# Three modulated layers mixing tokens, with MLPs and a routed expert stage

A Trainium2 kernel in Tile, and a series of changes to it. Each change is traced through the code, then its result is given.

The kernel unrolls its printed loops in Python and carries 256 tokens (512 with the context in the first layer) through token mixing, MLPs and a routed expert stage. Many matrix products on the tensor engine use operands split into a high and a low float32r part and three matmuls into PSUM; the scalar and vector engines evacuate the results, and weights stream in by DMA. Tiles come from pools under tags such as `b4` with 21 slots, and `psum_tags` and `misc_tags` close one pool and open another between phases. Modulation vectors are computed block by block and kept as columns in `cfm` or as rows in `mods_dram`. The tile framework tracks each access in code order and generates the semaphores and slot releases that order the engines.

## The inputs

The reference program's inputs, by name, type and shape:

~~~text
x: float32 [1, 256, 1024]
c: float32 [1, 1024]
ctx: float32 [1, 256, 1024]
c_ctx: float32 [1024]
w_mod: float32 [2, 1024, 6144]
b_mod: float32 [2, 6144]
ln_g: float32 [2, 2, 1024]
ln_b: float32 [2, 2, 1024]
mlp_w1: float32 [2, 1024, 4096]
mlp_w2: float32 [2, 4096, 1024]
ev_w_in: float32 [1, 1024, 3104]
ev_ret_theta: float32 [1, 2, 4]
ev_gla_gk_w: float32 [1, 2, 16, 256]
ev_gla_gk_b: float32 [1, 2, 256]
ev_gla_norm_g: float32 [1, 128]
ev_w_out: float32 [1, 1024, 1024]
od_w_qkv: float32 [1, 1024, 1536]
od_sink: float32 [1, 16]
od_w_out: float32 [1, 1024, 1024]
c_2: float32 [1, 1024]
w_ada_2: float32 [1, 1024, 6144]
b_ada_2: float32 [1, 6144]
norm1_g_2: float32 [1, 1024]
norm2_g_2: float32 [1, 1024]
w_in_2: float32 [1, 1024, 4168]
lb_logits_2: float32 [2, 512]
rec_out_g_2: float32 [1, 512]
q_norm_g_2: float32 [1, 64]
k_norm_g_2: float32 [1, 64]
idx_k_norm_g_2: float32 [1, 64]
idx_k_norm_b_2: float32 [1, 64]
attn_out_g_2: float32 [1, 512]
rel_bias_2: float32 [32, 8]
w_out_2: float32 [1, 1024, 1024]
w_rg_2: float32 [1, 1024, 4]
b_rg_2: float32 [1, 4]
w_re_2: float32 [1, 1024, 16]
b_re_2: float32 [1, 16]
w1_2: float32 [1, 16, 1024, 512]
w3_2: float32 [1, 16, 1024, 512]
w2_2: float32 [1, 16, 512, 1024]
~~~

## The kernel

This version passes the check below. Parts that the changes do not touch are left out, as marked.

~~~python
import math
from contextlib import ExitStack
import numpy as np
import concourse.bass as bass
import concourse.tile as tile
from concourse import mybir
F32 = mybir.dt.float32
F32R = mybir.dt.float32r
BF = mybir.dt.bfloat16
I32 = mybir.dt.int32
AF = mybir.ActivationFunctionType
OP = mybir.AluOpType
AX = mybir.AxisListType
PS = bass.MemoryType.PSUM
DR = bass.MemoryType.DRAM
ALPHA = 4.0 ** 0.25
NEG = -1.0e30
BUCKET_FROM = (12, 16, 23, 32, 46, 64, 91)
def shape_constants():
    i = np.arange(128)
    f = np.float32
    c = {}
# ... lines 23 to 77 left out
    c["tie"] = np.broadcast_to(np.tile(4.0 - np.arange(4), 8)[None, :], (128, 32))
    return {k: np.ascontiguousarray(v, dtype=f) for k, v in c.items()}
CONSTS = shape_constants()
COFF = {}
# ... lines 82 to 85 left out
NCONST = _o
def const_array():
    return np.concatenate([CONSTS[k] for k in COFF], axis=1)
def emit(tc, I, out, taps=None, stop=None):
# ... lines 90 to 92 left out
    def nm(p):
        cnt[0] += 1
        return f"{p}{cnt[0]}"
    pe, ve, ac, po, sy = nc.tensor, nc.vector, nc.scalar, nc.gpsimd, nc.sync
    cp = st.enter_context(tc.tile_pool(name="const", bufs=1))
    wr = st.enter_context(tc.tile_pool(name="wraw", bufs=5))
    wh = st.enter_context(tc.tile_pool(name="whi", bufs=4))
    wl = st.enter_context(tc.tile_pool(name="wlo", bufs=4))
    ps_st = st.enter_context(ExitStack())
    psum = {}
    def psum_tags(**tags):
        ps_st.pop_all().close()
        psum["pool"] = ps_st.enter_context(tc.tile_pool(name=nm("psum"), bufs=1, space=PS))
        psum["tags"] = tags
    def pst(tag, shape=(128, 512)):
        return psum["pool"].tile(list(shape), F32, name=nm(tag + "_"), tag=tag, bufs=psum["tags"][tag])
    dp = st.enter_context(tc.tile_pool(name="dram", bufs=1, space=DR))
    ap_ = st.enter_context(tc.tile_pool(name="act", bufs=1))
    def tap(name, ap):
        if taps and name in taps:
            sy.dma_start(taps[name], ap)
    NB = {"b4": 21, "sm": 24}
    mi_st = st.enter_context(ExitStack())
    misc = {}
    def misc_tags(**tags):
        mi_st.pop_all().close()
        misc["pool"] = mi_st.enter_context(tc.tile_pool(name=nm("misc"), bufs=1))
        misc["tags"] = tags
    def mt(tag, shape=(128, 512), dt=F32):
        return misc["pool"].tile(list(shape), dt, name=nm(tag + "_"), tag=tag, bufs=misc["tags"][tag])
    def t2(dt=F32, shape=(128, 512)):
        return mt("t2", shape, dt)
    def e2(dt=F32, shape=(128, 512)):
        return mt("e2", shape, dt)
    def md():
        return mt("md", (128, 128))
    def t1(dt=F32, shape=(128, 256)):
        return mt("t1", shape, dt)
    misc_tags(t2=8, ro=4, md=6, e2=3, t1=8)
    def t4(dt=F32, shape=(128, 1024)):
        return ap_.tile(list(shape), dt, name=nm("t4_"), tag="b4", bufs=NB["b4"])
    def sm(shape=(128, 16), dt=F32):
        return ap_.tile(list(shape), dt, name=nm("sm_"), tag="sm", bufs=NB["sm"])
    def mmps(shape=(128, 512)):
        return pst("g", shape)
    def xps(shape=(128, 512)):
        return pst("x", shape)
    psum_tags(g=4, x=4)
    CT = {}
    def cload(names, eng=None):
        for n in names:
            o, w = COFF[n]
            CT[n] = cp.tile([128, w], F32, name="c_" + n)
            (eng or ac).dma_start(CT[n], I["consts"][:, o:o + w])
    def cload_into(t, names):
        o0 = COFF[names[0]][0]
        w = sum(COFF[n][1] for n in names)
        ac.dma_start(t[:, :w], I["consts"][:, o0:o0 + w])
        p = 0
        for n in names:
            CT[n] = t[:, p:p + COFF[n][1]]
            p += COFF[n][1]
# ... lines 155 to 157 left out
    eps6 = cp.tile([128, 1], F32, name="eps6")
    eps5 = cp.tile([128, 1], F32, name="eps5")
    one = cp.tile([128, 1], F32, name="one")
# ... lines 161 to 163 left out
    mhalf = cp.tile([128, 8], F32, name="mhalf")
    ve.memset(mhalf, -0.5)
    def rsqrt(o, i, eps, scale=None):
        if scale is None:
            ve.tensor_scalar(o, i, eps, None, op0=OP.add)
# ... lines 169 to 171 left out
    def act(o, i, fn, **k):
        return ac.activation(o, i, fn, **k)
    def split(src, hi, lo, heng=None, leng=None):
        if heng is ve:
            ve.tensor_copy(hi, src)
        else:
            act(hi, src, AF.Copy)
        (leng or ve).tensor_sub(lo, src, hi.bitcast(F32))
    def wload(src):
        k, f = src.shape[1], src.shape[2]
        r = wr.tile([128, 2048], F32, name=nm("wr_"), tag="wr")
        v = r[:, :k * f].rearrange("p (k f) -> p k f", k=k)
        sy.dma_start(v, src)
        return v
    def wsplit(v, pairs=False, lengs=(None,)):
        nk, f = v.shape[1], v.shape[2]
        per = min(nk, 1024 // f)
        o = []
        for p in range(0, nk, per):
            h = wh.tile([128, 1024], F32R, name=nm("wh_"), tag="wh")[:, :per * f].rearrange("p (k f) -> p k f", k=per)
            l = wl.tile([128, 1024], F32R, name=nm("wl_"), tag="wl")[:, :per * f].rearrange("p (k f) -> p k f", k=per)
            src = v[:, p:p + per]
            if pairs:
                for a in range(2):
                    split(src.rearrange("p k (a i d) -> p a k i d", a=2, i=4)[:, a],
                          h.rearrange("p k (i a d) -> p a k i d", a=2, i=4)[:, a],
                          l.rearrange("p k (i a d) -> p a k i d", a=2, i=4)[:, a])
            else:
                split(src, h, l, leng=lengs[p // per % len(lengs)])
            o += [(h[:, j], l[:, j]) for j in range(per)]
        return o
    def h4(dt=F32R):
        return ap_.tile([128, 1024], dt, name=nm("h4_"), tag="b4", bufs=NB["b4"])
    class Opnd:
# ... lines 206 to 211 left out
        def _v(self, t):
            return t.rearrange("p (k n) -> p k n", n=self.n)
        def pair(self, k):
            g, j = divmod(k, self.per)
            return self._v(self.hi[g])[:, j], self._v(self.lo[g])[:, j]
        def span(self, k, nk, c0, c1):
            g, j = divmod(k, self.per)
            return self._v(self.hi[g])[:, j:j + nk, c0:c1], self._v(self.lo[g])[:, j:j + nk, c0:c1]
        def __getitem__(self, k):
            return self.pair(k)
    def kview(w2d, k0, nk, c0, ncol):
        return w2d[k0 * 128:(k0 + nk) * 128, c0:c0 + ncol].rearrange("(k p) f -> p k f", p=128)
    def c128(c):
        return slice(c * 128, (c + 1) * 128)
    def mm3(ps, ah, al, bh, bl, start, stop):
        pe.matmul(ps, ah, bh, start=start, stop=False)
        pe.matmul(ps, ah, bl, start=False, stop=False)
        pe.matmul(ps, al, bh, start=False, stop=stop)
    def gemm_f(w2d, c0, ncol, aT, ntok, evac, pairs=False):
        nm_ = ncol // 128
        ps = [mmps((128, ntok)) for _ in range(nm_)]
# ... lines 233 to 242 left out
    def mm_t(ps, aT, tsl, k, w, start, stop, cs=slice(None)):
        ah, al = aT[k]
        pe.matmul(ps, ah[:, tsl], w[0][:, cs], start=start, stop=False)
        pe.matmul(ps, ah[:, tsl], w[1][:, cs], start=False, stop=False)
        pe.matmul(ps, al[:, tsl], w[0][:, cs], start=False, stop=stop)
    def gemm_t(w2d, c0, ncol, aT, toks, evac):
        ps = {t: mmps((128, ncol)) for t in toks}
        for half in range(2):
# ... lines 251 to 257 left out
    ac.dma_start(crow[0:8], I["c"].rearrange("b (k p) -> (b k) p", p=128))
    ac.dma_start(crow[8:16], I["c_ctx"].rearrange("(k p) -> k p", p=128))
    ac.dma_start(crow[16:24], I["c_2"].rearrange("b (k p) -> (b k) p", p=128))
    csil = t1()[:24, :128]
    act(csil, crow, AF.Silu)
    cps = xps((128, 24))
    pe.transpose(cps, csil, ident[:24, :24])
    cT1 = cp.tile([128, 8, 32], F32, name="cT1")
    cT2 = cp.tile([128, 8, 32], F32, name="cT2")
# ... lines 267 to 271 left out
    brA = cp.tile([96, 128], F32, name="brA")
    brB = cp.tile([48, 128], F32, name="brB")
    ac.dma_start(brA, I["b_mod"].rearrange("i (j p) -> (i j) p", p=128))
    ac.dma_start(brB, I["b_ada_2"].rearrange("i (j p) -> (i j) p", p=128))
    MOD = [(I["w_mod"][0], cT1, brA, 0, 2), (I["w_mod"][1], cT1, brA, 48, 2), (I["w_ada_2"][0], cT2, brB, 0, 1)]
    cfm = [cp.tile([128, n, 48], F32, name=f"cfm{i}") for i, (_, _, _, _, n) in enumerate(MOD)]
    mods_dram = [dp.tile([n, 6144], F32, name=f"mods{i}") for i, n in enumerate((2, 1, 1))]
    def mods_ev(i, blk):
        w2d, cT, br, j0, _ = MOD[i]
        nb = br.shape[0]
        ps = xps((128, 128))
        for a in range(4):
            j = j0 + blk * 4 + a
            pe.matmul(ps[32 * a:32 * a + 32, :], ident[:nb, j:j + 1].to_broadcast([nb, 32]), br, start=True, stop=False,
                      skip_group_check=True, tile_position=(0, 32 * a))
        for half in range(2):
            v = wload(kview(w2d, half * 4, 4, blk * 512, 512))
            for k in range(4):
                for a in range(4):
                    pe.matmul(ps[32 * a:32 * a + 32, :], cT[:, half * 4 + k, :], v[:, k, c128(a)], start=False,
                              stop=half == 1 and k == 3, skip_group_check=True, tile_position=(0, 32 * a))
        ev = md()
        act(ev, ps, AF.Copy)
        return ev
    def mods_col(i, blk, ev):
        p2 = xps((128, 128))
        pe.transpose(p2, ev, ident)
        n = MOD[i][4]
        ve.tensor_copy(cfm[i][:, :, blk * 4:blk * 4 + 4], p2.rearrange("p (a r) -> p r a", r=32)[:, :n])
    def mods(i, blk):
        mods_col(i, blk, mods_ev(i, blk))
    def mods_rows(i, blk, col=False):
        ev = mods_ev(i, blk)
        if col:
            mods_col(i, blk, ev)
        for r in range(2 if i == 0 else 1):
            po.dma_start(mods_dram[i][r, blk * 512:(blk + 1) * 512].rearrange("(a f) -> a f", a=4), ev[r:r + 97:32, :])
    def vec(i, v, r):
        return cfm[i][:, r, v * 8:v * 8 + 8]
    xin = []
    for s, nme in enumerate(("x", "ctx")):
        for a in range(2):
            t_ = t4()
            ac.dma_start(t_, I[nme][0, a * 128:(a + 1) * 128, :])
            xin.append(t_)
    def affine_split(ps, dst, k, nk, c0, n, sc, bi):
        h = t2()
        hv = h[:, :nk * n].rearrange("p (a b) -> p a b", a=nk)
        for j in range(nk):
            act(hv[:, j], ps[:, j], AF.Identity, scale=sc[:, k + j:k + j + 1], bias=bi[:, k + j:k + j + 1])
        hi, lo = dst.span(k, nk, c0, c0 + n)
        split(hv, hi, lo, heng=ve)
    def transpose_in(srcs, dst, c0, sc, bi, ks=range(0, 8, 2)):
        for k in ks:
            ps = xps((128, 2, 256))
            for j in range(2):
                for a in range(2):
                    pe.transpose(ps[:, j, a * 128:(a + 1) * 128], srcs[a][:, (k + j) * 128:(k + j + 1) * 128], ident)
            affine_split(ps, dst, k, 2, c0, 256, sc, bi)
    W = I["ev_w_in"][0]
    TOK = (0, 1, 2, 3)
    vb = {}
    s1 = cp.tile([128, 2, 8], F32, name="s1_0")
# ... lines 335 to 355 left out
    th = cp.tile([128, 8], F32, name="th")
    ac.dma_start(th, bass.AP(tensor=I["ev_ret_theta"].tensor, offset=I["ev_ret_theta"].offset, ap=[[0, 128], [1, 8]]))
    lg = cp.tile([128, 8], F32, name="lg")
# ... lines 359 to 372 left out
        def f(m, ps):
            if m % 2 == 0:
                big[0] = t4()
            d = big[0][:, (m % 2) * 512:(m % 2) * 512 + 512]
            if m < 2:
                dst_q[m] = d
                act(d, ps, AF.Copy, scale=sq)
            else:
                dst_k[m - 2] = d
                act(d, ps, AF.Copy, scale=sk)
# ... lines 383 to 385 left out
        def f(t, ps):
            if t % 2 == 0:
                big[0] = t4()
            dst[t] = big[0][:, (t % 2) * 512:(t % 2) * 512 + 512]
            act(dst[t], ps, AF.Copy)
        return f
    gate_dram = dp.tile([2, 512, 512], F32, name="gates")
    def ev_gate(i):
        def f(t, ps):
            g = e2()
            act(g, ps, AF.Tanh, scale=0.5)
            ve.scalar_tensor_tensor(g, g, 1.0, ps, op0=OP.add, op1=OP.mult)
            po.dma_start(gate_dram[i, t * 128:(t + 1) * 128, :], g)
        return f
# ... lines 400 to 470 left out
    ngr = cp.tile([128, 128], F32, name="ngr")
# ... lines 472 to 474 left out
    for blk in range(2):
        q, k = qb[blk], kb[blk]
        V = []
        for d in range(2):
            G = CT["gla_f" if d == 0 else "gla_b"]
# ... lines 480 to 484 left out
            for c in (2, 3, 0, 1):
                ps = xps()
                pe.matmul(ps[:, :384], la[c][:, d * 256 + blk * 128:d * 256 + blk * 128 + 128], G, start=True, stop=True)
                E = t2()
# ... lines 489 to 510 left out
            def m(o_, l_, r_, s_=True, e_=True):
                pe.matmul(o_, l_, r_, start=s_, stop=e_, skip_group_check=True)
# ... lines 513 to 551 left out
    def ret_decay(head):
        lf, lb = lg[:, head:head + 1], lg[:, 4 + head:5 + head]
        D = t4()
        DI, DX = D[:, 0:512], D[:, 512:1024]
# ... lines 556 to 563 left out
    def ret_scores(head):
        blk, hd = divmod(head, 2)
        pr = slice(64 * hd, 64 * hd + 64)
        DI, DX = dec[head]
        A = t4()
# ... lines 569 to 599 left out
    pcol = cp.tile([128, 2, 2, 2, 8], F32, name="pcol")
    ve.tensor_copy(pcol.rearrange("p g i j k -> p (g i j k)"), ps)
    def sc_bias(i, j, cs, cb, name, nrow=2):
        s_ = cp.tile([128, nrow, 8], F32, name=name + "s")
        b_ = cp.tile([128, nrow, 8], F32, name=name + "b")
        for r in range(nrow):
            ve.tensor_scalar_add(b_[:, r], cs[r], 1.0)
            ve.tensor_mul(s_[:, r], b_[:, r], pcol[:, 0, i, j])
            ve.tensor_mul(b_[:, r], b_[:, r], pcol[:, 1, i, j])
            ve.tensor_add(b_[:, r], b_[:, r], cb[r])
        return s_, b_
    s2, b2 = sc_bias(0, 0, [vec(0, 4, r) for r in range(2)], [vec(0, 3, r) for r in range(2)], "ln00")
    def brow1024(src_ap, eng=None):
        t_ = t4()
        (eng or po).dma_start(t_, bass.AP(tensor=src_ap.tensor, offset=src_ap.offset, ap=[[0, 128], [1, 1024]]))
        return t_
    def ln_stats(z, bs, hf):
        ve.bn_stats(bs[:, hf], z[:, hf * 512:(hf + 1) * 512])
    def ln_apply(z, bs):
        mv = sm((128, 4))
        ve.bn_aggr(mv[:, 0:2], bs)
        rsqrt(mv[:, 1:2], mv[:, 1:2], 1e-5)
        ve.tensor_scalar(mv[:, 2:3], mv[:, 0:1], mv[:, 1:2], -1.0, op0=OP.mult, op1=OP.mult)
        ve.tensor_scalar(z[:, 0:512], z[:, 0:512], mv[:, 0:1], mv[:, 1:2], op0=OP.subtract, op1=OP.mult)
        act(z[:, 512:1024], z[:, 512:1024], AF.Identity, scale=mv[:, 1:2], bias=mv[:, 2:3])
    def keep_x(z, rows, dst):
        xn = t4()
        po.tensor_tensor(xn, z, rows[0], op=OP.mult)
        po.tensor_tensor(xn, xn, rows[1], op=OP.add)
        po.dma_start(dst, xn)
    def tok_rows(d, t):
        return d[t * 128:(t + 1) * 128, :]
    def resid_half(ps, z, gate, cs, tmp):
        ve.tensor_mul(tmp, ps, gate[:, cs])
        ve.scalar_tensor_tensor(z[:, cs], z[:, cs], ALPHA, tmp, op0=OP.mult, op1=OP.add)
    HF = (slice(0, 512), slice(512, 1024))
    xcres = dp.tile([256, 1024], F32, name="xcres")
    xres = dp.tile([256, 1024], F32, name="xres")
    Wo = I["ev_w_out"][0]
    g1 = [brow1024(mods_dram[0][r, 2048:3072]) for r in range(2)]
    lnr = [brow1024(I["ln_g"][0, 0]), brow1024(I["ln_b"][0, 0])]
    z, bst = {}, {}
    for t in (2, 3, 0, 1):
# ... lines 643 to 645 left out
    h2T = Opnd(512)
    ps = {t: mmps() for t in (2, 3, 0, 1)}
    for half in (1, 0):
        w = wsplit(wload(kview(Wo, half * 4, 4, 0, 512)))
        for t in (2, 3, 0, 1):
            for k in range(4):
                mm_t(ps[t], yT, c128(t), half * 4 + k, w[k], half == 1 and k == 0, half == 0 and k == 3)
    for t in (2, 3, 0, 1):
        resid_half(ps[t], z[t], g1[t // 2], HF[0], e2())
# ... lines 655 to 659 left out
    for r in (1, 0):
        for t in (2 * r, 2 * r + 1):
            ps = mmps()
            for j, k in enumerate((4, 5, 6, 7, 0, 1, 2, 3)):
                mm_t(ps, yT, c128(t), k, w[k], j == 0, j == 7)
            resid_half(ps, z[t], g1[r], HF[1], e2())
            ln_stats(z[t], bst[t], 1)
            ln_apply(z[t], bst[t])
        transpose_in([z[2 * r], z[2 * r + 1]], h2T, 256 * r, s2[:, r], b2[:, r])
        for a in range(2):
            keep_x(z[2 * r + a], lnr, tok_rows(xcres if r else xres, a))
    for k in range(8):
        tap(f"h2h{k}", h2T[k][0].bitcast(F32))
        tap(f"h2l{k}", h2T[k][1].bitcast(F32))
    if stop == "l0a":
        st.close()
        return
    fills = [lambda b=b: mods(1, b) for b in (0, 2, 1, 3, 6, 8, 7, 9)]
    fills += [lambda b=b: mods_rows(1, b) for b in (4, 5, 10, 11)]
    fills += [lambda b=b: mods(2, b) for b in (0, 2, 1, 3)]
    fills += [lambda b=b: mods_rows(2, b) for b in (4, 5)]
    fills += [lambda b=b: mods_rows(2, b, True) for b in (6, 8, 7, 9)]
    fills += [lambda b=b: mods_rows(2, b) for b in (10, 11)]
    def fill():
        if fills:
            fills.pop(0)()
    def hidden(ps, hid, j, n):
        r, s = e2()[:, :n], e2()[:, :n]
        act(r, ps, AF.Relu)
        ve.tensor_mul(s, r, r)
        hi, lo = hid[j]
        split(s, hi, lo)
    W1, W2 = I["mlp_w1"][0], I["mlp_w2"][0]
    acc = {}
    def w1_unit(c, u):
        return wsplit(wload(kview(W1, 0, 8, c * 512 + u * 256, 256)))
    def w1_mm(ps, w, m, sl):
        ms = slice(m * 128, (m + 1) * 128)
        for k in range(8):
            ah, al = h2T[k]
            mm3(ps[:, sl], w[k][0][:, ms], w[k][1][:, ms], ah[:, sl], al[:, sl], k == 0, k == 7)
    def w2_mm(w, hid, t):
        ps = mmps()
        for k in range(4):
            mm_t(ps, hid, c128(t), k, w[k], k == 0, k == 3)
        return ps
    hids = [Opnd(512, nk=4)]
    w = [w1_unit(0, u) for u in range(2)]
    ps = [mmps() for _ in range(4)]
    for sl in (slice(256, 512), slice(0, 256)):
        for j in range(4):
# ... lines 711 to 713 left out
    for c in range(1, 9):
        if c < 8:
            hids.append(Opnd(512, nk=4))
        pw = []
        for u in range(2):
            if c < 8:
                w = w1_unit(c, u)
                for m in range(2):
                    ps = mmps()
                    w1_mm(ps, w, m, slice(0, 512))
                    hidden(ps, hids[c], 2 * u + m, 512)
                fill()
            w = wsplit(wload(kview(W2, (c - 1) * 4, 4, u * 512, 512)))
            if c == 8:
                pw.append(w)
                continue
            for t in range(4):
                ps = w2_mm(w, hids[c - 1], t)
                if c == 1 and u == 0:
                    acc[t] = t4()
                if c == 1:
                    act(acc[t][:, HF[u]], ps, AF.Copy)
                else:
                    ve.tensor_add(acc[t][:, HF[u]], ps, acc[t][:, HF[u]])
            fill()
        if c == 7:
            lnr = [brow1024(I["ln_g"][0, 1]), brow1024(I["ln_b"][0, 1])]
            g2 = [brow1024(mods_dram[0][r, 5120:6144]) for r in range(2)]
            for t in (2, 3, 0, 1):
                r = t // 2
                for cs in HF:
                    xr = t2()
                    po.dma_start(xr, tok_rows(xcres if r else xres, t % 2)[:, cs])
                    po.tensor_tensor(acc[t][:, cs], acc[t][:, cs], g2[r][:, cs], op=OP.mult)
                    ve.scalar_tensor_tensor(acc[t][:, cs], xr, ALPHA, acc[t][:, cs], op0=OP.mult, op1=OP.add)
    while fills:
        fill()
    s1_1, b1_1 = sc_bias(0, 1, [vec(1, 1, r) for r in range(2)], [vec(1, 0, r) for r in range(2)], "ln01")
    xres1 = dp.tile([256, 1024], F32, name="xres1")
    hT = Opnd(512)
    for r in (1, 0):
        for t in (2 * r, 2 * r + 1):
            bs = sm((128, 2, 6))
            for hf in range(2):
                ps = w2_mm(pw[hf], hids[7], t)
                tmp = e2()
                ve.tensor_mul(tmp, ps, g2[r][:, HF[hf]])
                ve.tensor_add(acc[t][:, HF[hf]], acc[t][:, HF[hf]], tmp)
                ln_stats(acc[t], bs, hf)
            ln_apply(acc[t], bs)
        transpose_in([acc[2 * r], acc[2 * r + 1]], hT, 256 * r, s1_1[:, r], b1_1[:, r])
    for a in range(2):
        keep_x(acc[a], lnr, tok_rows(xres1, a))
    for k in range(8):
        tap(f"hh{k}", hT[k][0].bitcast(F32))
        tap(f"hl{k}", hT[k][1].bitcast(F32))
    if stop == "l0":
        st.close()
        return
    identb = cp.tile([128, 128], BF, name="identb")
    ve.tensor_copy(identb, ident)
    cload_into(t4(), ["cosk", "sink", "perm", "wm"])
    wmb = cp.tile([128, 2, 128], BF, name="wmb")
    ve.tensor_copy(wmb.rearrange("p a b -> p (a b)"), CT["wm"])
    sinkr = cp.tile([128, 16], F32, name="sinkr")
    po.dma_start(sinkr, bass.AP(tensor=I["od_sink"].tensor, offset=I["od_sink"].offset, ap=[[0, 128], [1, 16]]))
    nsink = cp.tile([128, 16], F32, name="nsink")
    for cb in range(2):
        ve.tensor_scalar(nsink[:, cb * 8:cb * 8 + 8].rearrange("p (m h) -> p m h", h=2),
                         sinkr[:, cb * 8:cb * 8 + 8].rearrange("p (h m) -> p m h", h=2), -1.0, None, op0=OP.mult)
    W = I["od_w_qkv"][0]
# ... lines 785 to 830 left out
    T_ = [dict() for _ in pairs]
# ... lines 832 to 883 left out
    N_ = len(pairs)
# ... lines 885 to 902 left out
    W = I["od_w_out"][0]
    def od_out(cb, half):
        r = wr.tile([128, 2048], F32, name=nm("wr_"), tag="wr")
# ... lines 906 to 912 left out
    lnr = [brow1024(I["ln_g"][1, 0]), brow1024(I["ln_b"][1, 0])]
    s2, b2 = sc_bias(1, 0, [vec(1, 4, 0)], [vec(1, 3, 0)], "ln10", nrow=1)
    z, bst = {}, {}
    for t in range(2):
# ... lines 917 to 920 left out
    xres2 = dp.tile([256, 1024], F32, name="xres2")
    for cb in range(2):
        w = sum([wsplit(od_out(cb, half)) for half in range(2)], [])
        for t in range(2):
            ps = mmps()
            for k in range(8):
                mm_t(ps, aT, c128(t), k, w[k], k == 0, k == 7)
            resid_half(ps, z[t], g1, HF[cb], e2())
            ln_stats(z[t], bst[t], cb)
            if cb == 1:
                tap(f"z1_{t}", z[t])
                ln_apply(z[t], bst[t])
    transpose_in([z[0], z[1]], h2T, 0, s2[:, 0], b2[:, 0])
    for a in range(2):
        keep_x(z[a], lnr, tok_rows(xres2, a))
    W1, W2 = I["mlp_w1"][1], I["mlp_w2"][1]
    accp = {(t, hf): xps() for t in range(2) for hf in range(2)}
    hids = [None] * 8
    for c in range(9):
        pw = []
        for u in range(2):
            if c < 8:
# ... lines 943 to 945 left out
                for m in range(2):
                    ps = mmps((128, 256))
                    w1_mm(ps, w, m, slice(0, 256))
                    hidden(ps, hids[c], 2 * u + m, 256)
            if c:
                pw.append(wsplit(wload(kview(W2, (c - 1) * 4, 4, u * 512, 512))))
                if c == 8:
                    continue
                for t in range(2):
                    for k in range(4):
                        mm_t(accp[t, u], hids[c - 1], c128(t), k, pw[u][k], c == 1 and k == 0, False)
    for t in range(2):
        for hf in range(2):
            for k in range(4):
                mm_t(accp[t, hf], hids[7], c128(t), k, pw[hf][k], False, k == 3)
    n_row = t1()[:16, :128]
    ac.dma_start(n_row[0:8], I["norm1_g_2"].rearrange("i (k p) -> (i k) p", p=128))
    ac.dma_start(n_row[8:16], I["norm2_g_2"].rearrange("i (k p) -> (i k) p", p=128))
    ps = xps((128, 16))
    pe.transpose(ps, n_row, ident[:16, :16])
    ncol = cp.tile([128, 16], F32, name="ncol")
    ve.tensor_copy(ncol, ps)
    sB1 = cp.tile([128, 8], F32, name="sB1")
    sB2 = cp.tile([128, 8], F32, name="sB2")
    bB1, bB2 = vec(2, 0, 0), vec(2, 3, 0)
    ve.scalar_tensor_tensor(sB1, vec(2, 1, 0), 1.0, ncol[:, 0:8], op0=OP.add, op1=OP.mult)
    ve.scalar_tensor_tensor(sB2, vec(2, 4, 0), 1.0, ncol[:, 8:16], op0=OP.add, op1=OP.mult)
    g2 = brow1024(mods_dram[1][0, 5120:6144])
    lnr = [brow1024(I["ln_g"][1, 1]), brow1024(I["ln_b"][1, 1])]
    x2 = []
    xs = []
    def rms_rows(x, sq_to):
        ss = sm((128, 1))
        act(sq_to, x, AF.Square, accum_out=ss)
        rsqrt(ss, ss, 1e-6, 1.0 / 1024)
        return ss
    for a in range(2):
# ... lines 983 to 991 left out
        ve.tensor_add(zz, zz, lnr[1])
        x2.append(zz)
        w_ = t4()
        ss = rms_rows(zz, w_)
        ve.tensor_scalar(w_, zz, ss, None, op0=OP.mult)
        xs.append(w_)
    tap("x2", x2[0])
    hB = Opnd(256)
    transpose_in(xs, hB, 0, sB1, bB1)
    if stop == "l1":
        st.close()
        return
    misc_tags(t2=8, E=2, S=1, ro=2, md=10, t1=5)
    W = I["w_in_2"][0]
    lbr = [t2(), t2()]
    for r in range(2):
        ac.dma_start(lbr[r], bass.AP(tensor=I["lb_logits_2"].tensor, offset=I["lb_logits_2"].offset + r * 512,
                                     ap=[[0, 128], [1, 512]]))
    mxl = t2()
    ve.tensor_tensor(mxl, lbr[0], lbr[1], op=OP.max)
# ... lines 1012 to 1038 left out
    def ev_to(dst):
        return lambda t, ps: act(dst[:, t * 512:(t + 1) * 512], ps, AF.Copy)
    def ev_iq(m, ps):
        act(iqT[:, m * 256:(m + 1) * 256], ps, AF.Copy, scale=0.125)
    def ev_qk(dst, cc):
        def f(t, ps):
            sq = t2()
            act(sq, ps, AF.Square)
            ss = sm((128, 8))
            ve.tensor_reduce(ss, sq.rearrange("p (h d) -> p h d", h=8), axis=AX.X, op=OP.add)
            rsqrt(ss, ss, 1e-6, 1.0 / 64)
            ve.tensor_tensor(sq.rearrange("p (h d) -> p h d", h=8), ps.rearrange("p (h d) -> p h d", h=8),
                             ss[:, :, None].to_broadcast([128, 8, 64]), op=OP.mult)
            def turn():
                p2 = xps((128, 4, 128))
                for m in range(4):
                    pe.transpose(p2[:, m], sq[:, m * 128:(m + 1) * 128], ident)
                act(dst.rearrange("p (m n) -> p m n", m=4)[:, :, t * 128:(t + 1) * 128], p2, AF.Copy,
                    scale=colp[:, cc:cc + 1])
            later.append(turn)
        return f
    PROJ = [("t", 512, ev_rf), ("f", 0, ev_rq), ("t", 1536, ev_rg), ("t", 1024, ev_to(vv)),
# ... lines 1061 to 1101 left out
    colp = cp.tile([128, 8], F32, name="colp")
# ... lines 1103 to 1111 left out
    ocol = cp.tile([128, 8], F32, name="ocol")
# ... lines 1113 to 1165 left out
    rb = cp.tile([32, 8], F32, name="rb")
# ... lines 1167 to 1173 left out
    btab = dp.tile([8, 384], F32, name="btab")
    po.dma_start(btab, tb)
    psum_tags(g=2, c=1, s=1, x=2)
    O = [mt("ro") for _ in range(2)]
    U = [dict() for _ in range(8)]
    def h_decay(u):
        h, t = divmod(u, 2)
        D = U[u]
# ... lines 1182 to 1185 left out
        E = mt("E", (128, 8, 128))
# ... lines 1187 to 1193 left out
    def h_scores(u):
        h, t = divmod(u, 2)
        D = U[u]
        ps = pst("s", (128, 8, 128))
        pe.matmul(ps[:, 7], D["ks"], D["qs"], start=True, stop=True, skip_group_check=True)
        for l_ in range(7):
            pe.matmul(ps[:, l_], D["K"][:, l_], D["Q"][:, l_], start=True, stop=True, skip_group_check=True)
        Sm = mt("S", (128, 8, 128))
        ve.tensor_mul(Sm.rearrange("p l n -> p (l n)"), ps.rearrange("p l n -> p (l n)"), CT["hm"])
        D["A"] = md()
        ve.tensor_reduce(D["A"], Sm.rearrange("p l n -> p n l"), axis=AX.X, op=OP.add)
        if t == 1:
            px = xps((128, 128))
            pe.matmul(px, U[u - 1]["7"], D["7"], start=True, stop=True)
            D["X"] = md()
            act(D["X"], px, AF.Copy)
    def h_out(u):
        h, t = divmod(u, 2)
        D = U[u]
        o = xps((128, 128))
        hs, hs1 = c128(h), c128(4 + h)
        if t == 0:
            pe.matmul(o, D["A"], vv[:, hs], start=True, stop=True)
        else:
            pe.matmul(o, D["X"], vv[:, hs], start=True, stop=False)
            pe.matmul(o, D["A"], vv[:, hs1], start=False, stop=True)
        act(O[t][:, hs], o, AF.Copy)
    mb, scw = {}, {}
    def scores(tq):
        nk = 128 * (tq + 1)
        sc, work = t1()[:, :nk], t1()[:, :nk]
        scw[tq] = sc, work
        per = 512 // nk
        groups = [[2 * (j + i) + o for j in range(per)] for i in range(0, 4, per) for o in range(2)]
        for gi, grp in enumerate(groups):
            ps = xps((128, per, nk))
            for j, hh in enumerate(grp):
                pr = slice(64 * (hh % 2), 64 * (hh % 2) + 64)
                pe.matmul(ps[:, j], iqT[pr, (hh // 2) * 256 + tq * 128:(hh // 2) * 256 + tq * 128 + 128],
                          ikT[pr, :nk], start=True, stop=True, skip_group_check=True)
            r = t2((F32), (128, per, nk))
            act(r, ps, AF.Relu)
            for j, hh in enumerate(grp):
                first = admt[:, 0:128] if tq == 0 else admt[:, 128:384]
                ve.scalar_tensor_tensor(sc, r[:, j], iws[tq][:, hh:hh + 1], first if gi == 0 and j == 0 else sc,
                                        op0=OP.mult, op1=OP.add)
        tap(f"score{tq}", sc)
    def top8(tq, rnd):
# ... lines 1242 to 1246 left out
        if rnd == 7:
            mb[tq] = cp.tile([128, 128 * (tq + 1)], BF, name=f"mb{tq}")
# ... lines 1249 to 1251 left out
    for u in range(10):
        todo = later[:]
        later.clear()
        if u < 8:
            h_decay(u)
            p_step(8 + u)
        if 1 <= u <= 8:
            h_scores(u - 1)
        if u >= 2:
            h_out(u - 2)
        for f in todo:
            f()
        if u in (2, 3):
            scores(3 - u)
        if u >= 3:
            for a in rounds[:2]:
                top8(*a)
            rounds = rounds[2:]
        if u == 6:
            Bt = [t4(), t4()]
            for h in range(8):
                b_ = btab[h, :]
                po.dma_start(Bt[h // 4][:, (h % 4) * 256:(h % 4) * 256 + 256],
                             bass.AP(tensor=b_.tensor, offset=b_.offset, ap=[[1, 128], [1, 256]]))
    for a in rounds:
        top8(*a)
    psum_tags(s=3, t=1, o=1, g=3)
    mixT = Opnd(256)
    def out_T(y, k0, t):
        ps = pst("t", (128, 4, 128))
        for m in range(4):
            pe.transpose(ps[:, m], y[:, m * 128:(m + 1) * 128], ident)
        hi, lo = mixT.span(k0, 4, t * 128, t * 128 + 128)
        for m in range(4):
# ... lines 1286 to 1288 left out
    def rec_out(t):
        sq = t2()
        act(sq, O[t], AF.Square)
        ss = sm((128, 4))
        ve.tensor_reduce(ss, sq.rearrange("p (a b) -> p a b", a=4), axis=AX.X, op=OP.add)
        rsqrt(ss, ss, 1e-6, 1.0 / 128)
        for h in range(4):
            ve.scalar_tensor_tensor(sq[:, c128(h)], O[t][:, c128(h)], ss[:, h:h + 1],
                                    rgs[:, t * 512 + h * 128:t * 512 + h * 128 + 128], op0=OP.mult, op1=OP.mult)
        out_T(sq, 0, t)
    pairs = [(tq, m) for tq in (1, 0) for m in range(4)]
    T_ = [dict() for _ in pairs]
    den = {tq: sm((128, 8)) for tq in range(2)}
    oo = {}
    def d_scores(i):
        tq, m = pairs[i]
        nk = 128 * (tq + 1)
        T_[i]["s"] = []
        for hd in range(2):
            s_ = pst("s", (128, nk))
            T_[i]["s"].append(s_)
            pr = slice(64 * hd, 64 * hd + 64)
            hh = 2 * m + hd
            pe.matmul(s_, aqT[pr, m * 256 + tq * 128:m * 256 + tq * 128 + 128], akT[pr, m * 256:m * 256 + nk],
                      start=True, stop=False, skip_group_check=True)
            pe.matmul(s_, CT["anti"], Bt[hh // 4][:, (hh % 4) * 256 + 256 - nk:(hh % 4) * 256 + 256], start=False,
                      stop=False, skip_group_check=True)
            pe.matmul(s_, identb, mb[tq], start=False, stop=True, skip_group_check=True)
    def d_max(i):
        nmx = T_[i]["nmx"] = sm((128, 2))
        for hd in range(2):
            ve.tensor_reduce(nmx[:, hd:hd + 1], T_[i]["s"][hd], axis=AX.X, op=OP.max, negate=True)
# ... lines 1321 to 1326 left out
    def d_turn(i):
        tq, m = pairs[i]
        pt = T_[i]["pt"] = pst("t", (128, 2, tq + 1, 128))
        for hd in range(2):
            for c in range(tq + 1):
                pe.transpose(pt[:, hd, c], T_[i]["e"][:, hd, c128(c)], ident)
# ... lines 1333 to 1345 left out
    def att_out(tq):
# ... lines 1347 to 1349 left out
        at = t2(F32, (128, 8, 64))
        ve.tensor_tensor(at, o, rd[:, :, None].to_broadcast([128, 8, 64]), op=OP.mult)
        tap(f"att{tq}", at.rearrange("p h d -> p (h d)"))
        sq = t2(F32, (128, 8, 64))
        po.tensor_tensor(sq, at, at, op=OP.mult)
        ss = sm((128, 8))
        ve.tensor_reduce(ss, sq, axis=AX.X, op=OP.add)
        rsqrt(ss, ss, 1e-6, 1.0 / 64)
        ve.tensor_tensor(at, at, ss[:, :, None].to_broadcast([128, 8, 64]), op=OP.mult)
        out_T(at.rearrange("p h d -> p (h d)"), 4, tq)
    W = I["w_out_2"][0]
    g1 = brow1024(mods_dram[2][0, 2048:3072])
    ow, ops = {}, {}
    def ow_split(half, cb):
        ow[half, cb] = wsplit(wload(kview(W, half * 4, 4, cb * 512, 512)), lengs=(ve, po))
    def o_mm(half, t, cb):
        if half == 0:
            ops[t, cb] = mmps()
        for k in range(4):
            mm_t(ops[t, cb], mixT, c128(t), half * 4 + k, ow[half, cb][k], half == 0 and k == 0, half == 1 and k == 3)
    d_scores(0)
    d_max(0)
    for i in range(9):
        if i + 1 < 8:
            d_scores(i + 1)
        if i < 8:
            d_exp(i)
# ... lines 1377 to 1380 left out
        if i >= 1:
            d_av(i - 1)
        if i < 8:
            d_turn(i)
        if i in (0, 1):
            rec_out(1 - i)
        if i in (1, 2):
            ow_split(0, i - 1)
        if i in (4, 5, 6):
            o_mm(0, 1 - (i - 4) // 2, i % 2)
        if i == 5:
            att_out(1)
        if i in (5, 6):
            ow_split(1, i - 5)
    x3 = x2
    def x3_add(t, cb):
        cs = HF[cb]
        tmp = t2()
        ve.tensor_mul(tmp, ops[t, cb], g1[:, cs])
        ve.tensor_add(x3[t][:, cs], x3[t][:, cs], tmp)
    att_out(0)
    for t in (1, 0):
        for cb in range(2):
            if (t, cb) not in ops:
                o_mm(0, t, cb)
            o_mm(1, t, cb)
            x3_add(t, cb)
    tap("x3", x3[0])
    if stop == "mix":
        st.close()
        return
    psum_tags(g=4, x=4)
    misc_tags(t2=9, t1=6)
    wg = t1(F32, (128, 8, 20))
    ac.dma_start(wg[:, :, 0:4], I["w_rg_2"][0].rearrange("(k p) f -> p k f", p=128))
    ac.dma_start(wg[:, :, 4:20], I["w_re_2"][0].rearrange("(k p) f -> p k f", p=128))
    brt = cp.tile([128, 20], F32, name="brt")
    ac.dma_start(brt[:, 0:4], bass.AP(tensor=I["b_rg_2"].tensor, offset=I["b_rg_2"].offset, ap=[[0, 128], [1, 4]]))
    ac.dma_start(brt[:, 4:20], bass.AP(tensor=I["b_re_2"].tensor, offset=I["b_re_2"].offset, ap=[[0, 128], [1, 16]]))
    mct = t2()
    cload_into(mct, ["lt", "slot", "tie"])
    ones = t1()[:, :128]
    po.memset(ones, 1.0)
    wgs = t1(F32, (128, 8, 20))
    ve.tensor_tensor(wgs, wg, sB2[:, :, None].to_broadcast([128, 8, 20]), op=OP.mult)
    lps = [xps((128, 20)) for _ in range(2)]
    for t in range(2):
        for k in range(8):
            pe.matmul(lps[t], bB2[:, k:k + 1].to_broadcast([128, 128]), wg[:, k], start=k == 0, stop=False,
                      skip_group_check=True)
    def logits_in(t):
        ss = sm((128, 4))
        w_ = t4()
        for hf in range(2):
            act(w_[:, HF[hf]], x3[t][:, HF[hf]], AF.Square, accum_out=ss[:, hf:hf + 1])
        ve.tensor_tensor(ss[:, 2:3], ss[:, 0:1], ss[:, 1:2], op=OP.add)
        rsqrt(ss[:, 2:3], ss[:, 2:3], 1e-6, 1.0 / 1024)
        ve.tensor_scalar(w_[:, HF[0]], x3[t][:, HF[0]], ss[:, 2:3], None, op0=OP.mult)
        act(w_[:, HF[1]], x3[t][:, HF[1]], AF.Copy, scale=ss[:, 2:3])
        for g in range(2):
            ps = xps((128, 4, 128))
            for j in range(4):
                pe.transpose(ps[:, j], w_[:, c128(4 * g + j)], ident)
            if g:
                ve.tensor_copy(hmT[:, 4 * g:4 * g + 4, c128(t)], ps)
            else:
                act(hmT[:, 4 * g:4 * g + 4, c128(t)], ps, AF.Copy)
        for k in range(8):
            pe.matmul(lps[t], hmT[:, k, c128(t)], wgs[:, k], start=False, stop=k == 7, skip_group_check=True)
        hi, lo = h4(), h4()
        split(w_, hi, lo)
        po.dma_start(xs_dram[t * 128:(t + 1) * 128, :], w_)
        return hi, lo
    hmT_ = [t4() for _ in range(2)]
    class HmT:
        def __getitem__(self, ix):
            p, k, c = ix
            if isinstance(k, slice):
                return hmT_[k.start // 4].rearrange("p (k n) -> p k n", k=4)[p, :, c]
            return hmT_[k // 4].rearrange("p (k n) -> p k n", k=4)[p, k % 4, c]
    hmT = HmT()
    xs_dram = dp.tile([256, 1024], F32, name="xs_dram")
    xhl = [None, None]
    for t in (1, 0):
        xhl[t] = logits_in(t)
    R_ = t2(F32, (128, 400))
    off = 0
    def rv(*shape):
        nonlocal off
        n = int(np.prod(shape))
        v = R_[:, off:off + n]
        off += n
        if len(shape) == 2:
            v = v.rearrange("p (a b) -> p a b", a=shape[0])
        elif len(shape) == 3:
            v = v.rearrange("p (a b c) -> p a b c", a=shape[0], b=shape[1])
        return v
    tie = CT["tie"][:, 0:8].rearrange("p (a b) -> p a b", a=2)
    lgt = rv(2, 20)
    for t in (1, 0):
        ve.tensor_tensor(lgt[:, t], lps[t], brt, op=OP.add)
    gm, g_oh, tm2 = rv(2, 1), rv(2, 4), rv(2, 1)
    def first_max(src, oh, mx):
        ve.tensor_reduce(mx, src, axis=AX.X, op=OP.max)
        ve.tensor_tensor(oh, src, mx.to_broadcast([128, 2, 4]), op=OP.is_equal)
        ve.tensor_tensor(oh, oh, tie, op=OP.mult)
        ve.tensor_reduce(tm2, oh, axis=AX.X, op=OP.max)
        ve.tensor_tensor(oh, oh, tm2.to_broadcast([128, 2, 4]), op=OP.is_equal)
    gl = lgt[:, :, 0:4]
    first_max(gl, g_oh, gm)
    ps = xps((128, 3, 4))
    pe.matmul(ps[:, 0], CT["lt"], g_oh[:, 0], start=True, stop=True, skip_group_check=True)
    pe.matmul(ps[:, 1], CT["lt"], g_oh[:, 1], start=True, stop=False, skip_group_check=True)
    pe.matmul(ps[:, 1], ones, g_oh[:, 0], start=False, stop=True, skip_group_check=True)
    pe.matmul(ps[:, 2], ones, g_oh[:, 0], start=True, stop=False, skip_group_check=True)
    pe.matmul(ps[:, 2], ones, g_oh[:, 1], start=False, stop=True, skip_group_check=True)
    rk4, rank = rv(2, 4), rv(2, 1)
    ve.tensor_tensor(rk4, ps[:, 0:2], g_oh, op=OP.mult)
    ve.tensor_reduce(rank, rk4, axis=AX.X, op=OP.add)
    Gr = h4()
    Gv = Gr.rearrange("p (t g s) -> p t g s", t=2, g=4)
    for g in range(4):
        for t in range(2):
            ve.tensor_scalar(Gv[:, t, g], CT["slot"], rank[:, t], g_oh[:, t, g:g + 1], op0=OP.is_equal, op1=OP.mult)
    xg = Opnd(512)
    def gather(k):
        ps = xps()
        for part in range(2):
            for t in range(2):
                pe.matmul(ps, xhl[t][part][:, c128(k)], Gr[:, HF[t]], start=part == 0 and t == 0, stop=part == 1 and t == 1)
        a = t2()
        act(a, ps, AF.Identity, scale=sB2[:, k:k + 1], bias=bB2[:, k:k + 1])
# ... lines 1513 to 1544 left out
    ovi = cp.tile([128, 2], I32, name="ovi")
    ve.tensor_copy(ovi, ovm)
    cbs = cp.tile([128, 4, 4], F32, name="cbs")
# ... lines 1548 to 1552 left out
    GT = h4()
# ... lines 1554 to 1560 left out
    acc = x3
    def experts(steps, last):
        yp = [None, None]
        def w_part(Wd, xop, sl):
# ... lines 1565 to 1622 left out
    def put(t, cs):
        sy.dma_start(out[0, t * 128:(t + 1) * 128, cs], acc[t][:, cs])
# ... lines 1625 to 1667 left out
        def wdyn(wn, e):
            v = I[wn][0].rearrange("(g e) d f -> g e d f", e=4)[bass.ds(ovg, 1), e]
            return v.rearrange("a d f -> (a d) f")
# ... lines 1671 to 1673 left out
def kernel(**inputs):
# ... lines 1675 to 1680 left out
    for name, a in data.items():
        a = np.ascontiguousarray(a)
        arrays[name + "_in"] = a
        I[name] = nc.dram_tensor(name + "_in", a.shape, mybir.dt.from_np(a.dtype), kind="ExternalInput").ap()
    out = nc.dram_tensor("out_0", (1, 256, 1024), F32, kind="ExternalOutput").ap()
# ... lines 1686 to 1690 left out
~~~

## The check

Each version is built for the chip and then run in the instruction-level simulator with its race detector on. The run must end, and the outputs must be finite and agree with the reference within bounds. A version can fail by a data race (a PSUM bank conflict among them), a semaphore race, a deadlock, NaN or inf, wrong values, a read of memory that it has not written, or a refusal by the build. The simulator fills memory that was never written with NaN and refuses most reads of bytes that still belong to an earlier tile. Tile gives a tile its slot at its first write; tiles of one tag take their slots in the order in which the code first writes them, while other ready work may be reordered; a deadlock over slots is found when the kernel is built.

## Change 1, to the kernel above

This one passes the check and is taken as given; some later changes start from it.

~~~diff
--- before.py
+++ after.py
@@ -1367,6 +1367,21 @@
             ops[t, cb] = mmps()
         for k in range(4):
             mm_t(ops[t, cb], mixT, c128(t), half * 4 + k, ow[half, cb][k], half == 0 and k == 0, half == 1 and k == 3)
+    rt = t4()
+    wg, wgs = [rt[:, o:o + 160].rearrange("p (k n) -> p k n", k=8) for o in (288, 448)]
+    ones, brt = rt[:, 608:736], rt[:, 736:756]
+    cload_into(rt, ["lt", "slot", "tie"])
+    ac.dma_start(wg[:, :, 0:4], I["w_rg_2"][0].rearrange("(k p) f -> p k f", p=128))
+    ac.dma_start(wg[:, :, 4:20], I["w_re_2"][0].rearrange("(k p) f -> p k f", p=128))
+    ac.dma_start(brt[:, 0:4], bass.AP(tensor=I["b_rg_2"].tensor, offset=I["b_rg_2"].offset, ap=[[0, 128], [1, 4]]))
+    ac.dma_start(brt[:, 4:20], bass.AP(tensor=I["b_re_2"].tensor, offset=I["b_re_2"].offset, ap=[[0, 128], [1, 16]]))
+    def router_in():
+        po.memset(ones, 1.0)
+        ve.tensor_tensor(wgs, wg, sB2[:, :, None].to_broadcast([128, 8, 20]), op=OP.mult)
+        ps = pst("s", (128, 20))
+        for k in range(8):
+            pe.matmul(ps, bB2[:, k:k + 1].to_broadcast([128, 128]), wg[:, k], start=k == 0, stop=k == 7)
+        ve.tensor_add(brt, brt, ps)
     d_scores(0)
     d_max(0)
     for i in range(9):
~~~

## Change 2, on top of change 1

~~~diff
--- before.py
+++ after.py
@@ -1399,6 +1399,8 @@
             d_turn(i)
         if i in (0, 1):
             rec_out(1 - i)
+        if i == 6:
+            router_in()
         if i in (1, 2):
             ow_split(0, i - 1)
         if i in (4, 5, 6):
@@ -1424,25 +1426,6 @@
     if stop == "mix":
         st.close()
         return
-    psum_tags(g=4, x=4)
-    misc_tags(t2=9, t1=6)
-    wg = t1(F32, (128, 8, 20))
-    ac.dma_start(wg[:, :, 0:4], I["w_rg_2"][0].rearrange("(k p) f -> p k f", p=128))
-    ac.dma_start(wg[:, :, 4:20], I["w_re_2"][0].rearrange("(k p) f -> p k f", p=128))
-    brt = cp.tile([128, 20], F32, name="brt")
-    ac.dma_start(brt[:, 0:4], bass.AP(tensor=I["b_rg_2"].tensor, offset=I["b_rg_2"].offset, ap=[[0, 128], [1, 4]]))
-    ac.dma_start(brt[:, 4:20], bass.AP(tensor=I["b_re_2"].tensor, offset=I["b_re_2"].offset, ap=[[0, 128], [1, 16]]))
-    mct = t2()
-    cload_into(mct, ["lt", "slot", "tie"])
-    ones = t1()[:, :128]
-    po.memset(ones, 1.0)
-    wgs = t1(F32, (128, 8, 20))
-    ve.tensor_tensor(wgs, wg, sB2[:, :, None].to_broadcast([128, 8, 20]), op=OP.mult)
-    lps = [xps((128, 20)) for _ in range(2)]
-    for t in range(2):
-        for k in range(8):
-            pe.matmul(lps[t], bB2[:, k:k + 1].to_broadcast([128, 128]), wg[:, k], start=k == 0, stop=False,
-                      skip_group_check=True)
     def logits_in(t):
         ss = sm((128, 4))
         w_ = t4()
@@ -1453,15 +1436,16 @@
         ve.tensor_scalar(w_[:, HF[0]], x3[t][:, HF[0]], ss[:, 2:3], None, op0=OP.mult)
         act(w_[:, HF[1]], x3[t][:, HF[1]], AF.Copy, scale=ss[:, 2:3])
         for g in range(2):
-            ps = xps((128, 4, 128))
+            ps = pst("s", (128, 4, 128))
             for j in range(4):
                 pe.transpose(ps[:, j], w_[:, c128(4 * g + j)], ident)
             if g:
                 ve.tensor_copy(hmT[:, 4 * g:4 * g + 4, c128(t)], ps)
             else:
                 act(hmT[:, 4 * g:4 * g + 4, c128(t)], ps, AF.Copy)
+        lps[t] = pst("t" if t else "o", (128, 20))
         for k in range(8):
-            pe.matmul(lps[t], hmT[:, k, c128(t)], wgs[:, k], start=False, stop=k == 7, skip_group_check=True)
+            pe.matmul(lps[t], hmT[:, k, c128(t)], wgs[:, k], start=k == 0, stop=k == 7)
         hi, lo = h4(), h4()
         split(w_, hi, lo)
         po.dma_start(xs_dram[t * 128:(t + 1) * 128, :], w_)
@@ -1475,9 +1459,10 @@
             return hmT_[k // 4].rearrange("p (k n) -> p k n", k=4)[p, k % 4, c]
     hmT = HmT()
     xs_dram = dp.tile([256, 1024], F32, name="xs_dram")
-    xhl = [None, None]
+    xhl, lps = [None, None], [None, None]
     for t in (1, 0):
         xhl[t] = logits_in(t)
+    misc_tags(t2=9, t1=6)
     R_ = t2(F32, (128, 400))
     off = 0
     def rv(*shape):
@@ -1503,6 +1488,7 @@
         ve.tensor_tensor(oh, oh, tm2.to_broadcast([128, 2, 4]), op=OP.is_equal)
     gl = lgt[:, :, 0:4]
     first_max(gl, g_oh, gm)
+    psum_tags(g=4, x=4)
     ps = xps((128, 3, 4))
     pe.matmul(ps[:, 0], CT["lt"], g_oh[:, 0], start=True, stop=True, skip_group_check=True)
     pe.matmul(ps[:, 1], CT["lt"], g_oh[:, 1], start=True, stop=False, skip_group_check=True)
~~~

The change calls `router_in` at `i == 6`, drops the later router setup, moves `psum_tags` and `misc_tags` down, and puts `lps` in tags `t` and `o`. Two things are to be checked: whether the `bB2` term reaches `lgt` exactly once per token tile through `brt`, and whether tags `b4`, `s`, `t` and `o` have a slot for each first write in `logits_in` while `rt` stays live.

`router_in` runs eight matmuls of `bB2` against `wg` into one `ps`, and `ve.tensor_add(brt, brt, ps)` adds the sum to the bias once. The same call writes `wgs` and `ones`. `logits_in` opens `lps[t]` with `start=k == 0` and takes its right operand from `wgs`, not `wg`. Then `ve.tensor_tensor(lgt[:, t], lps[t], brt, op=OP.add)` runs once for each t, so the term enters each token tile once.

In `b4`, `logits_in` works beside two `x3` tiles, `rt` and two `hmT_` tiles; its two calls add two `w_` and four `h4()` tiles, which makes 11 of 21. `Gr`, made from `CT["slot"]` in `rt`, and the eight tiles of `xg` bring this to at most 20 by the printed operands. Tag `s` has three slots for four transpose tiles, each emptied by `act` or `ve.tensor_copy` within its call. Tags `t` and `o` have one slot each, and the attention code that uses them ends with `att_out(0)`, above. `lps[1]` takes `t` and `lps[0]` takes `o`; both are read into `lgt` before `psum_tags(g=4, x=4)` closes their pool. The printed tiles of `logits_in` come through `sm`, `t4`, `h4` and `pst`, none from the misc pool.

Verdict: it passes the check.

Result: the version passed the check.

## Change 3, to the kernel above

~~~diff
--- before.py
+++ after.py
@@ -1488,6 +1488,7 @@
         ve.tensor_tensor(oh, oh, tm2.to_broadcast([128, 2, 4]), op=OP.is_equal)
     gl = lgt[:, :, 0:4]
     first_max(gl, g_oh, gm)
+    psum_tags(g=4, x=4)
     ps = xps((128, 3, 4))
     pe.matmul(ps[:, 0], CT["lt"], g_oh[:, 0], start=True, stop=True, skip_group_check=True)
     pe.matmul(ps[:, 1], CT["lt"], g_oh[:, 1], start=True, stop=False, skip_group_check=True)
~~~

The change closes the PSUM pool after `first_max` and opens a new one with the tags `g=4, x=4` before the rank matmuls. Two things are to be checked: whether no PSUM tile of the closed pool, `lps` included, is accessed after that point, and whether the first writes in the new pool are ordered after the last accesses to the banks they reuse.

Between the earlier `psum_tags(g=4, x=4)` and the new one, six PSUM tiles are taken, all through `xps`: two `lps` and two `ps` in each of the two `logits_in` calls. Each `ps` is read by `act` or `ve.tensor_copy` into `hmT` inside its call. Each `lps[t]` is read by `ve.tensor_tensor(lgt[:, t], lps[t], brt, op=OP.add)`, and `first_max` works on `gl`, a view of `lgt` in SBUF. These reads stand above the new line.

The first write in the new pool is the matmul of `CT["lt"]` with `g_oh[:, 0]`. The vector instructions that make `g_oh` span both t, so they need both adds. Each add needs the last matmul into its `lps[t]`, and those matmuls need the copies out of both `ps`. The data chain puts every old access ahead of that write. `gather` writes later still, since `Gr` needs `rank` from the same matmuls. The tags ask for 4 plus 4 tiles of one bank, the eight banks that the Trainium skill's PSUM page gives, and the closed pool has returned its banks.

Verdict: it passes the check.

Result: the version passed the check.

## Change 4, on top of change 1

~~~diff
--- before.py
+++ after.py
@@ -1399,6 +1399,8 @@
             d_turn(i)
         if i in (0, 1):
             rec_out(1 - i)
+        if i == 6:
+            router_in()
         if i in (1, 2):
             ow_split(0, i - 1)
         if i in (4, 5, 6):
~~~

The change calls `router_in` at `i == 6` of the attention loop, while the later router setup stays in place. Two things are to be checked: whether tag `s`, with three slots, can give `router_in` its `ps` among the tiles of `d_scores`, and whether `wg`, `wgs`, `ones` and `brt` name the loaded parts of `rt` at the call and the later setup's tiles afterwards.

`d_scores(i + 1)` writes two `s` tiles, and at i = 6 they belong to pair 7. `d_exp(6)` and `d_turn(6)` stand above `router_in()` and need nothing from it, so the third slot comes free for `ps`. `ve.tensor_add(brt, brt, ps)` then reads it, and iteration 7 calls no `d_scores`. In `b4`, `rt` now lives beside two `x2`, two `Bt`, `g1`, `aqT`, `akT`, `rgs` and four tiles' worth of `mixT`: 13 of 21 by the printed operands.

The four names are variables of `emit`, and `router_in` looks them up when it runs. At i = 6 they are views of `rt`: loads have filled `wg` and `brt` in columns 0:4 and 4:20, and the call itself writes `ones` and `wgs` before its matmuls. `wg = t1(F32, (128, 8, 20))` and the other rebindings stand below the loop, where loads, `po.memset` and `ve.tensor_tensor` fill the new tiles. The new `brt` holds only the two loaded biases and `lps` receives the `bB2` term, so it is counted once.

Verdict: it passes the check.

Result: the version passed the check.
